# A change to a kernel

A Trainium2 kernel in Tile. Each change is traced through the code before it is run; then its result is given, and at the end why.

## The inputs

From the reference program:

~~~python
D_MODEL = 1024
BATCH = 1
SEQ = 1024
DEPTH = 1
PLE_DIM = 256
RMS_EPS = 1e-6
RET_HEADS = 8
RET_HEAD_DIM = 64
RET_WIDTH = RET_HEADS * RET_HEAD_DIM
RET_CHUNK = 128
RET_GN_EPS = 1e-5
ROPE_BASE = 10000.0
RWKV_HEADS = 8
RWKV_HEAD_DIM = 64
RWKV_WIDTH = RWKV_HEADS * RWKV_HEAD_DIM
DECAY_LORA = 64
AAA_LORA = 64
GATE_LORA = 128
RWKV_GN_EPS = 64e-5
L2_EPS = 1e-12
PEER_HEADS = 8
PEER_N_KEYS = 128
PEER_N_EXPERTS = PEER_N_KEYS * PEER_N_KEYS
PEER_QUERY_DIM = 256
PEER_HALF = PEER_QUERY_DIM // 2
PEER_TOPK = 16
PEER_TOKEN_BLOCK = 128
RET_SIZES = (RET_WIDTH, RET_WIDTH, RET_WIDTH, RET_WIDTH)
RWKV_SIZES = (RWKV_WIDTH, RWKV_WIDTH, RWKV_WIDTH, DECAY_LORA, AAA_LORA, GATE_LORA)
GATE_SIZES = (D_MODEL, D_MODEL)
RET_COLS = sum(RET_SIZES)
RWKV_COLS = sum(RWKV_SIZES)
GATE_COLS = sum(GATE_SIZES)
IN_COLS = RET_COLS + RWKV_COLS + GATE_COLS
kernel_name = 'hybrid_retention_rwkv7_peer_block'
~~~

The reference program's inputs, by name, type and shape:

~~~text
x: float32 [1, 1024, 1024]
p: float32 [1, 1, 1024, 256]
g_mix: float32 [1, 1024]
w_in: float32 [1, 1024, 5888]
ret_gn_g: float32 [1, 512]
rwkv_mu: float32 [1, 1792]
rwkv_w0: float32 [1, 512]
rwkv_w_up: float32 [1, 64, 512]
rwkv_a0: float32 [1, 512]
rwkv_a_up: float32 [1, 64, 512]
rwkv_g_up: float32 [1, 128, 512]
rwkv_k_k: float32 [1, 512]
rwkv_k_a: float32 [1, 512]
rwkv_r_k: float32 [1, 8, 64]
rwkv_gn_g: float32 [1, 512]
rwkv_gn_b: float32 [1, 512]
w_ret_br: float32 [1, 512, 1024]
w_rwkv_br: float32 [1, 512, 1024]
w_o: float32 [1, 1024, 1024]
g_ffn: float32 [1, 1024]
w_pq: float32 [1, 1024, 2048]
peer_sub_keys: float32 [1, 8, 2, 128, 128]
peer_u: float32 [1, 16384, 1024]
peer_v: float32 [1, 16384, 1024]
g_ple: float32 [1, 1024]
w_ple_gate: float32 [1, 1024, 1024]
w_ple_up: float32 [1, 256, 1024]
g_final: float32 [1024]
~~~

## The kernel

This version passes the check below. Parts that the changes do not touch are left out, as marked.

~~~python
import math
from contextlib import ExitStack
import numpy as np
import concourse.bass as bass
import concourse.tile as tile
from concourse import mybir
F32 = mybir.dt.float32
F16 = mybir.dt.float16
F32R = mybir.dt.float32r
BF16 = mybir.dt.bfloat16
I32 = mybir.dt.int32
U32 = mybir.dt.uint32
AF = mybir.ActivationFunctionType
ALU = mybir.AluOpType
AX = mybir.AxisListType
PSUM = bass.MemoryType.PSUM
P = 128
D = 1024
S = 1024
T = 256
NB = T // 128
NC = T // 64
NP = S // T
KAPPA = math.exp(-0.5)
LOWEST = -3.0e38
RET0, RWKV0, GATE0 = 0, 2048, 3840
def _blockdiag(b):
    z = np.zeros((128, 128), np.float32)
    z[:64, :64] = b
    z[64:, 64:] = b
    return z
def make_consts():
    parts, off = [], {}
    def add(name, a):
        off[name] = (sum(p.shape[1] for p in parts), a.shape[1])
        parts.append(np.ascontiguousarray(a, np.float32))
    i = np.arange(128)
    t = np.arange(64)
    one = np.ones((64, 64), np.float32)
    add("ident", np.eye(128))
    add("iota", np.tile(np.arange(128)[None], (128, 1)))
    persistent = sum(p.shape[1] for p in parts)
    gam = 1.0 - 2.0 ** (-5.0 - np.arange(8))
    add("rdec", np.repeat(gam ** 128, 64).reshape(4, 128).T)
    add("i2", np.vstack([np.eye(64)] * 2))
    add("bones", _blockdiag(one))
    add("hsel", np.repeat(np.eye(2), 64, 0))
    add("cent", _blockdiag(np.eye(64) - 1.0 / 64))
    add("scanm", np.tile((np.arange(256) % 64 != 0)[None], (128, 1)))
    def lvl(l):
        return ((t[:, None] // (2 * l) == t[None, :] // (2 * l))
                & (t[:, None] % (2 * l) >= l) & (t[None, :] % (2 * l) < l)).astype(np.float32)
    masks = sum(p.shape[1] for p in parts)
    add("causT", i[:, None] <= i[None, :])
    lt = (t[None, :] < t[:, None])
    add("mAM", np.vstack([np.hstack([one, lt])] * 2))
    le = (t[:, None] <= t[None, :])
    add("mBN", np.vstack([np.hstack([one, le])] * 2))
    add("mBase", np.vstack([np.hstack([one, one]), np.hstack([one, le])]))
    for l in (1, 2, 4, 8, 16, 32):
        add(f"lvl{l}", _blockdiag(lvl(l)))
# ... lines 62 to 69 left out
    rot = cs.transpose(0, 1, 3, 2, 4).reshape(S, 4 * 256).astype(f4)
    return np.concatenate(parts, 1), off, (persistent, masks), rot
VEC = [("g_mix", 8), ("g_ffn", 8), ("g_ple", 8), ("rwkv_mu", 14), ("rwkv_w0", 4), ("rwkv_a0", 4),
       ("rwkv_k_k", 4), ("rwkv_k_a", 4), ("rwkv_r_k", 4), ("rwkv_gn_g", 4), ("rwkv_gn_b", 4)]
VOFF = {}
# ... lines 75 to 78 left out
NVEC = _o
def bcast_rows(ap, n):
    return bass.AP(tensor=ap.tensor, offset=ap.offset, ap=[[0, P], [1, n]])
class Builder:
    def __init__(self, ctx, tc, ins, out, off, npers, dbg=None):
        self.ctx, self.tc, self.nc = ctx, tc, tc.nc
        self.i, self.out, self.off, (self.npers, self.nmask) = ins, out, off, npers
        self.dbg = dbg or {}
        self.uid = 0
        self.ph = "s"
    def nm(self, s):
        self.uid += 1
        return f"{self.ph}.{s}_{self.uid}"
    def dump(self, key, ap, dst_slice=None):
        if key in self.dbg:
            d = self.dbg[key]
            self.nc.sync.dma_start(d if dst_slice is None else dst_slice(d), ap)
    def setup(self):
        nc, tc = self.nc, self.tc
        self.q = nc.scalar if self.cfg["mq"] else nc.sync
        self.cp = self.ctx.enter_context(tc.tile_pool(name="cp", bufs=1))
        cp = self.cp
        self.cpers = cp.tile([P, self.npers], F32, name="cpers")
        self.q.dma_start(self.cpers, self.i["c_misc"][:, :self.npers])
        self.ident = self.cpers[:, 0:128]
        self.iota = self.cpers[:, 128:256]
        self.iota16 = cp.tile([P, 16], F16, name="iota16")
        nc.vector.tensor_copy(self.iota16, self.iota[:, 0:16])
        self.iota8 = cp.tile([P, 128, 8], BF16, name="iota8")
        nc.vector.tensor_copy(self.iota8, self.iota[:, :, None].to_broadcast([P, 128, 8]))
        self.vt = cp.tile([P, NVEC], F32, name="vt")
        self.rw_state = cp.tile([64, 4, 128], F32, name="rw_state")
        self.ret_state = cp.tile([P, 4, 128], F32, name="ret_state")
        nc.vector.memset(self.rw_state, 0.0)
        nc.vector.memset(self.ret_state, 0.0)
        self.omu = cp.tile([P, 14], F32, name="omu")
        self.zlast = cp.tile([P, 14], F32, name="zlast")
        nc.vector.memset(self.zlast, 0.0)
        self.oka = cp.tile([P, 4], F32, name="oka")
        self.x1d = tc.dram_tile([S, D], F32, name="x1d")
        self.h2d = tc.dram_tile([S, D], F32, name="h2d")
        self.idsd = tc.dram_tile([S, 128], I32, name="idsd")
        self.gated = tc.dram_tile([S, 128], F32, name="gated")
        self.wd = tc.dram_tile([S, 128], F32, name="wd")
        self.x2d = tc.dram_tile([S, D], F32, name="x2d")
# ... lines 124 to 128 left out
        self.skd = tc.dram_tile([P, 16, 128], F32, name="skd")
        self.ijd = tc.dram_tile([P, 2, S], F32, name="ijd")
    def v(self, name, k=0):
        c = VOFF[name] + k
        return self.vt[:, c:c + 1]
    def const(self, name):
        o, n = self.off[name]
        if o >= self.nmask:
            return self.cmask[:, o - self.nmask:o - self.nmask + n]
        return self.cmix[:, o - self.npers:o - self.npers + n]
    def open_mixers(self):
        nc, tc = self.nc, self.tc
        mctx = self.mctx = ExitStack()
        def pool(name, bufs, **kw):
            return mctx.enter_context(tc.tile_pool(name=name, bufs=bufs, **kw))
        self.mc = pool("mc", 1)
        self.wk = pool("wk", 2)
        self.ps = pool("psmm", 4, space=PSUM)
        self.pt = self.pf
        self.pb = (2, 2, 2)
        self.stm = 0
        ncols = self.i["c_misc"].shape[1]
        self.cmix = self.mc.tile([P, self.nmask - self.npers], F32, name="cmix")
        self.q.dma_start(self.cmix, self.i["c_misc"][:, self.npers:self.nmask])
        self.cmask = self.mc.tile([P, ncols - self.nmask], BF16, name="cmask")
# ... lines 154 to 172 left out
        for k in range(2):
            RB1 = mc.tile([P, NC, 256], F32, name=f"RB1_{k}")
            RB2 = mc.tile([P, NC, 256], F32, name=f"RB2_{k}")
            for t in (RB1, RB2):
                nc.gpsimd.memset(t[:, :, 0:128], 0.0)
                nc.vector.tensor_copy(t[:, :, 128:192], i2[:, None, :].to_broadcast([P, NC, 64]))
            self.opsets.append((RB1, RB2))
        skr = self.i["peer_sub_keys"][0].rearrange("h c k d -> k (h c) d")
        for q in range(4):
# ... lines 182 to 187 left out
            st = self.st([P, 4, 128], "M")
            nc.scalar.copy(st.rearrange("p a b -> p (a b)"), pt)
            self.q.dma_start(self.skd[:, q * 4:q * 4 + 4, :], st)
    def flat(self, name):
        ap = self.i[name]
        n = 1
        for s_ in ap.shape:
            n *= s_
        return bass.AP(tensor=ap.tensor, offset=ap.offset, ap=[[1, n]])
    def mm(self):
        return self.ps.tile([P, 512], F32, tag="mm", name=self.nm("mm"), bufs=self.pb[0])
    def pr(self):
        return self.ps.tile([P, 512], F32, tag=f"pr{self.stm}", name=self.nm("pr"), bufs=self.pb[1])
    def st(self, shape, tag, dtype=F32):
        return self.wk.tile(shape, dtype, tag=f"{tag}{self.stm}", name=self.nm(tag), bufs=1)
    def pf(self):
        return self.ps.tile([P, 512], F32, tag="pf", name=self.nm("pf"), bufs=self.pb[2])
    def weights(self, src):
        nc, wp = self.nc, self.wp
        kc, n = src.shape[0] // P, src.shape[1]
        size, braw, bhi = self.wcfg
        step = min(kc, size // n)
        out = []
        for k0 in range(0, kc, step):
            raw = wp.tile([P, size], F32, tag="raw", name=self.nm("raw"), bufs=braw)
            hi = wp.tile([P, size], F32R, tag="whi", name=self.nm("whi"), bufs=bhi)
            lo = wp.tile([P, size], F32R, tag="wlo", name=self.nm("wlo"), bufs=bhi)
            rv, hv, lv = (t[:, :step * n].rearrange("p (k n) -> p k n", k=step) for t in (raw, hi, lo))
            nc.sync.dma_start(rv, src[k0 * P:(k0 + step) * P, :].rearrange("(k p) n -> p k n", p=P))
            with self.tc.high_priority():
                nc.scalar.copy(hv, rv)
                nc.vector.tensor_sub(lv, rv, hv)
            out += [(hv[:, k], lv[:, k]) for k in range(step)]
        return out
    def plain(self, src):
        kc, n = src.shape[0] // P, src.shape[1]
        size, bufs = self.wcfg[:2]
        step = min(kc, size // n)
        out = []
        for k0 in range(0, kc, step):
            raw = self.wp.tile([P, size], F32, tag="raw", name=self.nm("raw"), bufs=bufs)
            rv = raw[:, :step * n].rearrange("p (k n) -> p k n", k=step)
            self.nc.sync.dma_start(rv, src[k0 * P:(k0 + step) * P, :].rearrange("(k p) n -> p k n", p=P))
            out += [rv[:, k] for k in range(step)]
        return out
    def mm4(self, out, terms):
        for j, (l, r) in enumerate(terms):
            self.nc.tensor.matmul(out, l, r, start=(j == 0), stop=(j == len(terms) - 1))
    def mm3(self, out, terms):
        n = len(terms)
        for j, (lh, ll, rh, rl) in enumerate(terms):
            self.nc.tensor.matmul(out, lh, rh, start=(j == 0), stop=False)
            self.nc.tensor.matmul(out, lh, rl, start=False, stop=False)
            self.nc.tensor.matmul(out, ll, rh, start=False, stop=(j == n - 1))
    def rstd(self, x, eps=1e-6, n=D):
        nc, pool = self.nc, self.npool
        junk = pool.tile([P, D], BF16, tag="stage", name=self.nm("junk"), bufs=3 if pool is self.h1 else 1)
        st = pool.tile([P, 2], F32, tag="st", name=self.nm("st"), bufs=4)
        nc.scalar.activation(junk, x, AF.Square, accum_out=st[:, 0:1])
        nc.vector.tensor_scalar(st[:, 0:1], st[:, 0:1], 1.0 / n, eps, op0=ALU.mult, op1=ALU.add)
        self.rsqrt(st[:, 1:2], st[:, 0:1], pool=pool)
        return st[:, 1:2]
    def rsqrt(self, y, x, wide=None, pool=None):
        V = self.nc.vector
        n = x.shape[-1]
        t = pool.tile([P, n], F32, tag=f"rsq{n}", name=self.nm("rsq"), bufs=2) if pool else self.st([P, n], f"rsq{n}")
        V.tensor_scalar(y.bitcast(I32), x.bitcast(I32), -0.5, 1597463007.0, op0=ALU.mult, op1=ALU.add)
        for step in range(3):
            V.tensor_mul(t, x, y)
            V.scalar_tensor_tensor(t, t, -0.5, y, op0=ALU.mult, op1=ALU.mult)
            if wide is None or step < 2:
                V.scalar_tensor_tensor(y, t, 1.5, y, op0=ALU.add, op1=ALU.mult)
            else:
                sh = list(wide.shape)
                V.scalar_tensor_tensor(wide, t[:, :, None].to_broadcast(sh), 1.5, y[:, :, None].to_broadcast(sh),
                                       op0=ALU.add, op1=ALU.mult)
    def to_T(self, xs, gname, hi, lo):
        nc = self.nc
        for kc in range(8):
            pt = self.mm()[:, :T]
            for tb in range(NB):
                nc.tensor.transpose(pt[:, tb * 128:(tb + 1) * 128], xs[tb][:, kc * 128:(kc + 1) * 128], self.ident)
            g = self.v(gname, kc)
            nc.scalar.activation(hi[:, kc, :], pt, AF.Copy, scale=g)
            nc.vector.scalar_tensor_tensor(lo[:, kc, :], pt, g, hi[:, kc, :], op0=ALU.mult, op1=ALU.subtract)
    def project(self, t0, n):
        self.ph = f"P{t0}"
        nc, h1 = self.nc, self.h1
        self.t0, self.n = t0, n
        self.chunk = n if n <= 512 else n // 2
        hT = [h1.tile([P, 8, n], F32R, tag=f"hT{k}", name=self.nm("hT")) for k in range(2)]
        self.rgn = h1.tile([P, 512], F32, tag="rgn", name=self.nm("rgn"))
        self.q.dma_start(self.rgn, bcast_rows(self.flat("ret_gn_g"), 512))
        self.lora = h1.tile([P, 512], F32, tag="lora", name=self.nm("lora"))
        self.q.dma_start(self.lora[0:64], self.i["rwkv_w_up"][0])
        self.q.dma_start(self.lora[64:128], self.i["rwkv_a_up"][0])
        self.gup = h1.tile([P, 512], F32, tag="gup", name=self.nm("gup"))
        self.q.dma_start(self.gup, self.i["rwkv_g_up"][0])
        for b2 in range(n // T):
            xs = []
            for tb in range(NB):
                self.stm = tb
                x = self.st([P, D], "FQ")
                r0 = t0 + b2 * T + tb * 128
                self.q.dma_start(x, self.i["x"][0, r0:r0 + 128, :])
                r = self.rstd(x)
# ... lines 294 to 297 left out
    def columns(self, w):
        for c0 in range(0, self.n, self.chunk):
            tt = slice(c0, c0 + self.chunk)
            pz = self.mm()[:, :self.chunk]
            self.mm3(pz, [(*w[kc], self.hT[0][:, kc, tt], self.hT[1][:, kc, tt]) for kc in range(8)])
            yield slice(self.t0 + c0, self.t0 + c0 + self.chunk), pz
    def stage(self, bufs=3):
        return self.h1.tile([P, 512], F32, tag="stage", name=self.nm("stage"), bufs=bufs)
    def project_rwkv(self):
        self.ph = f"Pw{self.t0}"
# ... lines 308 to 340 left out
    def project_gates(self, cts):
        self.ph = f"Pg{self.t0}"
        nc = self.nc
        w_in = self.i["w_in"][0]
        for ct in cts:
            w = self.weights(w_in[:, GATE0 + ct * 128:GATE0 + ct * 128 + 128])
            for tt, pz in self.columns(w):
                o = self.stage()[:, :self.chunk]
                nc.scalar.activation(o, pz, AF.Sigmoid)
                self.q.dma_start(self.gd[ct % 8, :, ct // 8, tt], o)
    def project_ret(self, cts):
        self.ph = f"Pr{self.t0}"
        nc, wk, hT = self.nc, self.wk, self.hT
        w_in = self.i["w_in"][0]
        for ct in cts:
            w = self.weights(w_in[:, ct * 256:ct * 256 + 256])
            cs = slice(ct * 256, ct * 256 + 256)
            for tb in range(self.n // 128):
# ... lines 359 to 363 left out
                if ct < 4:
                    rt = self.h1.tile([P, 2, 128], F32, tag="rot", name=self.nm("rot"), bufs=2)
# ... lines 366 to 382 left out
    def retention(self, hf):
        self.ph = f"T{hf}"
        nc = self.nc
        R = self.ret_state
        for tb in range(NB):
# ... lines 388 to 453 left out
    def rwkv(self, hf):
        for p in range(4):
            self.rwkv_pair(hf, p)
    def rwkv_pair(self, hf, p):
        self.ph = f"R{hf}{p}"
# ... lines 459 to 461 left out
        V = nc.vector
        tt = slice(hf * T, hf * T + T)
        def wT(tag):
            return self.st([P, T], tag)
        def c3(ap):
            return ap.rearrange("p (c t) -> p c t", c=NC)
        def load(j, tag):
            t = wT(tag)
            self.q.dma_start(t, self.zsd[j, p, :, tt])
            return t
        zr, zk, zv, cs, a = (load(j, t) for j, t in enumerate(("zr", "zkk", "zvv", "cs", "aa")))
        V.tensor_tensor_scan(cs, self.const("scanm"), cs, 0.0, op0=ALU.mult, op1=ALU.add)
        E = self.st([P, NC, 65], "E")
# ... lines 475 to 490 left out
        k2 = wT("t1")
# ... lines 492 to 500 left out
        ST = self.st([P, NC + 1, 2, 64], "ST")
# ... lines 502 to 510 left out
        PC = self.st([64, 2, NC], "PC")
        nc.scalar.copy(PC.rearrange("p h c -> p (h c)"), pc[0:64, :2 * NC])
        FQ = self.rwkv_group(self.opsets[p % 2])
# ... lines 514 to 526 left out
        Y = wT("t1")
        nc.scalar.copy(Y, pY)
        self.dump("orwkv", Y, lambda d: d[p * 128:p * 128 + 128, tt])
        po = self.pr()[:, :T]
        nc.tensor.matmul(po, self.const("cent"), Y, start=True, stop=True)
        oc = wT("t2")
        nc.scalar.copy(oc, po)
        sq = wT("t1")
        nc.scalar.activation(sq, po, AF.Square)
# ... lines 536 to 538 left out
        V.tensor_mul(oc, oc, load(5, "zkk"))
        self.dump("yrwkv", oc, lambda d: d[p * 128:p * 128 + 128, tt])
        self.q.dma_start(self.yd[:, 4 + p, tt], oc)
    def head_rsqrt(self, sq, op, guard, scale=1.0):
        nc = self.nc
        pn = self.pr()
        for tb in range(NB):
# ... lines 546 to 552 left out
        for tb in range(NB):
# ... lines 554 to 557 left out
    def rwkv_group(self, ops):
        nc = self.nc
        RB1, RB2 = ops
        V = nc.vector
        def g4(tag):
            return self.st([P, NC, 128], tag)
        def bc(m, n):
            return m[:, None, :].to_broadcast([P, n, 128])
        def j4(t):
            return t.rearrange("p (j n) -> p j n", j=NC)
        M, LT, AM, BN = g4("M"), g4("LT"), g4("AM"), g4("BN")
        for half in range(2):
            p1, p2 = self.pr(), self.pr()
            sl = slice(half * 2, half * 2 + 2)
            for j in range(2):
                c = half * 2 + j
                nc.tensor.matmul(p1[:, j * 256:j * 256 + 256], RB2[:, c, 0:128], RB1[:, c, :], start=True, stop=True)
                nc.tensor.matmul(p2[:, j * 256:j * 256 + 256], RB1[:, c, 0:128], RB2[:, c, :], start=True, stop=True)
# ... lines 576 to 579 left out
            V.tensor_mul(BN[:, sl], q2[:, :, 128:256], bc(self.const("mBN"), 2))
            nc.scalar.copy(LT[:, sl], q2[:, :, 0:128])
        V.tensor_add(M, M, bc(self.ident, NC))
        for l in (2, 4, 8, 16, 32):
            X = g4("X")
# ... lines 585 to 587 left out
            MT = g4("MT")
            pt = self.pr()
            for j in range(NC):
                nc.tensor.transpose(pt[:, j * 128:j * 128 + 128], M[:, j], self.ident)
            nc.scalar.copy(MT.rearrange("p j n -> p (j n)"), pt)
            V.tensor_mul(X, j4(px), bc(self.const(f"lvl{l}"), NC))
            pm = self.pr()
# ... lines 595 to 600 left out
        Z = BN
        nc.scalar.copy(Z.rearrange("p j n -> p (j n)"), pz)
        FQ = self.st([P, 2, NC, 128], "FQ")
        r = [slice(0, 64), slice(64, 128)]
        for h in range(2):
            pb = self.pr()
# ... lines 607 to 612 left out
    def branches(self, u):
        self.ph = f"M{u}"
        nc, big = self.nc, self.big
        t0, n = self.cfg["mf"][u]
        yT = big.tile([P, 8, n], F32, tag="yT", name=self.nm("yT"))
        self.q.dma_start(yT, self.yd[:, :, t0:t0 + n])
        mT = big.tile([P, 8, n], F32, tag="mT", name=self.nm("mT"))
        wr, ww = self.i["w_ret_br"][0], self.i["w_rwkv_br"][0]
        for dt in range(8):
            dc = slice(dt * 128, dt * 128 + 128)
            sg = big.tile([P, 2, n], F32, tag="sg", name=self.nm("sg"), bufs=2)
            self.q.dma_start(sg, self.gd[dt, :, :, t0:t0 + n])
            w = self.plain(wr[:, dc]) + self.plain(ww[:, dc])
            for b in range(2):
# ... lines 627 to 631 left out
    def w_out(self, u, mT):
        self.ph = f"O{u}"
        nc, big = self.nc, self.big
        t0, n = self.cfg["mf"][u]
        wo = self.i["w_o"][0]
        xs = []
        for tb in range(n // 128):
            x = big.tile([P, D], F32, tag=f"x1_{tb}", name=self.nm("x1"))
            self.q.dma_start(x, self.i["x"][0, t0 + tb * 128:t0 + tb * 128 + 128, :])
            xs.append(x)
        for ct in range(4):
            cs = slice(ct * 256, ct * 256 + 256)
            w = self.plain(wo[:, cs])
            for tb in range(n // 128):
                tt = slice(tb * 128, tb * 128 + 128)
                po = self.mm()[:, :256]
                self.mm4(po, [(mT[:, kc, tt], w[kc]) for kc in range(8)])
                nc.vector.tensor_add(xs[tb][:, cs], xs[tb][:, cs], po)
        for tb in range(n // 128):
            self.dump("x1", xs[tb], lambda d: d[t0 + tb * 128:t0 + tb * 128 + 128, :])
        return xs
    def norm2(self, u, xs):
        self.ph = f"N{u}"
        nc, big = self.nc, self.big
        V = nc.vector
        t0, n = self.cfg["mf"][u]
        hT = big.tile([P, 8, n], F32, tag="h2T" if n <= T else "yT", name=self.nm("h2T"))
        for tb in range(n // 128):
            rows = slice(t0 + tb * 128, t0 + tb * 128 + 128)
            self.q.dma_start(self.x1d[rows, :], xs[tb])
            r = self.rstd(xs[tb])
            h2 = big.tile([P, D], F32, tag="row", name=self.nm("h2"))
# ... lines 664 to 673 left out
    def queries(self, u, hT):
        self.ph = f"F{u}"
        nc, big = self.nc, self.big
        t0, n = self.cfg["mf"][u]
        w_pq = self.i["w_pq"][0]
        for h in range(8):
            sk = big.tile([P, 2, 128], F32, tag="sk", name=self.nm("sk"), bufs=2)
            self.q.dma_start(sk, self.skd[:, 2 * h:2 * h + 2, :])
            qs = []
            for c in range(2):
# ... lines 684 to 687 left out
                qT = big.tile([P, n], F32, tag="qT", name=self.nm("qT"), bufs=3 if n <= T else 2)
                nc.scalar.copy(qT, pq)
                qs.append(qT)
            for b in range(0, n // 128, 2):
# ... lines 692 to 696 left out
                sc = big.tile([P, 2, 2, 128], F32, tag="sc", name=self.nm("sc"), bufs=2)
                nc.scalar.copy(sc, pS)
                b0 = t0 // 128 + b
                self.q.dma_start(self.scd[b0:b0 + 2, :, h].rearrange("b p c n -> p b c n"), sc)
    def choose(self, b):
        self.ph = f"S{b}"
        tv = self.sel.tile([P, 8, 2, 16], F32, tag="tv", name=self.nm("tv"), bufs=1)
        ti = self.sel.tile([P, 8, 2, 16], U32, tag="ti", name=self.nm("ti"), bufs=1)
        for h in range(0, 8, 2):
            sc = self.sel.tile([P, 2, 2, 128], F32, tag="oh", name=self.nm("sc"), bufs=2)
            self.q.dma_start(sc, self.scd[b, :, h:h + 2])
            for k in range(2):
                for c in range(2):
                    self.top16(tv[:, h + k, c, :], ti[:, h + k, c, :], sc[:, k, c, :])
        self.select(b, tv, ti)
    def top16(self, v, i, s):
        V = self.nc.vector
        V.max(v[:, 0:8], s)
        V.max_index(i[:, 0:8], v[:, 0:8], s)
        V.match_replace(s, v[:, 0:8], s, LOWEST)
        V.max(v[:, 8:16], s)
        V.max_index(i[:, 8:16], v[:, 8:16], s)
    BOXES = [(0, 1, 16), (1, 3, 8), (4, 4, 4), (8, 8, 1)]
    cfg = dict(nv=5, parts=((0, 256), (256, 768)), mq=0, vq=1, wp1=(512, 4, 4), mf=((0, 256), (256, 256), (512, 512)), wp2=(1024, 4, 0), nu=3,
               order="[0 w R0 r T0 g ] { M0 O0 N0 F0 } [1 w S0 S1 R1 r T1 R2 D0 g T2 D1 ] "
                     "{ M1 O1 N1 F1 | R3 T3 M2 S2 O2 N2 S3 F2 }",
               later=("D2 S4 D3 S5", "D4 D5 S6 S7", "G6 G7", ""), dense=3)
    def select(self, b, tv, ti):
        self.ph = f"S{b}"
        nc, wk = self.nc, self.sel
        V = nc.vector
        def t(tag, dt, shape=(8, 16)):
            return wk.tile([P, *shape], dt, tag=tag, name=self.nm(tag), bufs=2 if tag == "oh" else 1)
        cand = t("oh", F32, (8, 64))
        o = 0
        for i0, ni, nj in self.BOXES:
            sh = [P, 8, ni, nj]
            V.tensor_add(cand[:, :, o:o + ni * nj].rearrange("p h (i j) -> p h i j", i=ni),
                         tv[:, :, 0, i0:i0 + ni, None].to_broadcast(sh), tv[:, :, 1, None, 0:nj].to_broadcast(sh))
            o += ni * nj
        tih = t("tih", F16, (8, 2, 16))
        V.tensor_copy(tih, ti)
# ... lines 739 to 743 left out
        V.tensor_scalar(m, bp, 3, None, op0=ALU.logical_shift_right)
        V.tensor_scalar(n, bp, 2, None, op0=ALU.logical_shift_right)
# ... lines 746 to 752 left out
        V.scalar_tensor_tensor(m, n, 15.0, m, op0=ALU.add, op1=ALU.add)
        V.tensor_tensor(m, bp, m, op=ALU.bitwise_and)
        V.tensor_copy(rank[:, 1], m)
        ijf = t("ijf", F32, (2, 8, 16))
        sh = [P, 4, 16, 16]
        i16 = self.iota16[:, None, None, :].to_broadcast(sh)
        for c in range(2):
            for hh in (slice(0, 4), slice(4, 8)):
                oh = t("oh", F32, (8, 64)).rearrange("p a b -> p (a b)").bitcast(F16)
                oh = oh.rearrange("p (h k n) -> p h k n", h=4, k=16)
                V.tensor_tensor(oh, rank[:, c, hh, :, None].to_broadcast(sh), i16, op=ALU.is_equal)
                V.tensor_mul(oh, oh, tih[:, hh, c, None, :].to_broadcast(sh))
                for w in (8, 4, 2):
                    V.tensor_add(oh[:, :, :, 0:w], oh[:, :, :, 0:w], oh[:, :, :, w:2 * w])
                V.tensor_add(ijf[:, c, hh, :], oh[:, :, :, 0], oh[:, :, :, 1])
        ijf = ijf.rearrange("p c h k -> p c (h k)")
        gt, s8 = t("gt", F32), t("s8", F32, (2, 8))
        V.tensor_sub(gt, bv, bv[:, :, 0:1].to_broadcast([P, 8, 16]))
        nc.scalar.activation(gt, gt, AF.Exp)
        V.tensor_reduce(s8[:, 0], gt, axis=AX.X, op=ALU.add)
        V.reciprocal(s8[:, 1], s8[:, 0])
        V.tensor_mul(gt, gt, s8[:, 1, :, None].to_broadcast([P, 8, 16]))
        ids = t("ids", I32, (128,))
        V.scalar_tensor_tensor(ids, ijf[:, 0], 128.0, ijf[:, 1], op0=ALU.mult, op1=ALU.add)
        pt = self.pt()[:, :256]
        for j in range(2):
            nc.tensor.transpose(pt[:, j * 128:j * 128 + 128], ijf[:, j, :], self.ident)
        ijT = t("ijT", F32, (2, 128))
        nc.scalar.copy(ijT.rearrange("p a b -> p (a b)"), pt)
        rows = slice(b * 128, b * 128 + 128)
        self.q.dma_start(self.idsd[rows, :], ids)
        self.q.dma_start(self.gated[rows, :], gt.rearrange("p h k -> p (h k)"))
        self.q.dma_start(self.ijd[:, :, rows], ijT)
        self.dump("ids", ids, lambda d: d[rows, :])
        self.dump("gates", gt.rearrange("p h k -> p (h k)"), lambda d: d[rows, :])
    def open_dots(self, n):
        up = ExitStack()
        self.up = up.enter_context(self.tc.tile_pool(name=self.nm("up"), bufs=1, side="right"))
        self.nu = n
        return up
    def dots(self, b, direct=False):
        self.ph = f"D{b}"
        nc, up = self.nc, self.up
        V = nc.vector
        rows = slice(b * 128, b * 128 + 128)
        def t128(tag, dt=F32, bufs=1):
            return up.tile([P, 128], dt, tag=tag, name=self.nm(tag), bufs=bufs)
        ids, gt = t128("u_ids", I32), t128("u_gt")
        self.q.dma_start(ids, self.idsd[rows, :])
        self.q.dma_start(gt, self.gated[rows, :])
        h2 = up.tile([P, D], F32, tag="u_h2", name=self.nm("u_h2"), bufs=1)
        self.q.dma_start(h2, self.h2d[rows, :])
        act = t128("u_act")
        table = self.i["peer_u"][0]
        for k in range(128):
            u = up.tile([P, D], F32, tag="u", name=self.nm("u"), bufs=self.nu)
            nc.gpsimd.indirect_dma_start(out=u, out_offset=None, in_=table,
                                         in_offset=bass.IndirectOffsetOnAxis(ap=ids[:, k:k + 1], axis=0))
            V.scalar_tensor_tensor(u, u, 1.0, h2, op0=ALU.mult, op1=ALU.mult, accum_out=act[:, k:k + 1])
        self.dump("act", act, lambda d: d[rows, :])
        t = t128("u_t", bufs=1)
        nc.scalar.activation(t, act, AF.Square)
        V.tensor_scalar(t, t, 0.044715, 1.0, op0=ALU.mult, op1=ALU.add)
        V.tensor_mul(t, t, act)
        nc.scalar.activation(t, t, AF.Tanh, scale=math.sqrt(2.0 / math.pi))
        V.scalar_tensor_tensor(t, t, 1.0, act, op0=ALU.add, op1=ALU.mult)
        V.scalar_tensor_tensor(t, t, 0.5, gt, op0=ALU.mult, op1=ALU.mult)
        self.dump("w", t, lambda d: d[rows, :])
        if not direct:
            self.q.dma_start(self.wd[rows, :], t)
            return
        self.ph = f"G{b}"
        table = self.i["peer_v"][0]
        x = up.tile([P, D], F32, tag="u_h2", name=self.nm("u_x"), bufs=1)
        self.q.dma_start(x, self.x1d[rows, :])
        for k in range(128):
            u = up.tile([P, D], F32, tag="u", name=self.nm("v"), bufs=self.nu)
            nc.gpsimd.indirect_dma_start(out=u, out_offset=None, in_=table,
                                         in_offset=bass.IndirectOffsetOnAxis(ap=ids[:, k:k + 1], axis=0))
            V.scalar_tensor_tensor(x, u, t[:, k:k + 1], x, op0=ALU.mult, op1=ALU.add)
        self.q.dma_start(self.x2d[rows, :], x)
        self.dump("x2", x, lambda d: d[rows, :])
    def open_values(self):
        vc = ExitStack()
        e = vc.enter_context
        self.wl = e(self.tc.tile_pool(name="wl", bufs=1))
        self.vp = e(self.tc.tile_pool(name="vp", bufs=2))
        self.pacc = e(self.tc.tile_pool(name="pacc", bufs=4, space=PSUM))
        self.pw = e(self.tc.tile_pool(name="pw", bufs=3, space=PSUM))
        self.pt = lambda: self.pw.tile([P, 512], F32, tag="pw", name=self.nm("pt"))
        return vc
    def keys(self, q):
        self.ph = f"W{q}"
        nc, vp = self.nc, self.vp
        V = nc.vector
        t0 = q * 256
        ijf = vp.tile([P, 2, 256], F32, tag="x", name=self.nm("ijf"), bufs=1)
        self.q.dma_start(ijf, self.ijd[:, :, t0:t0 + 256])
        ij = vp.tile([P, 2, 256], BF16, tag="ij", name=self.nm("ij"))
        V.tensor_copy(ij, ijf)
        w3 = vp.tile([P, 3, 256], BF16, tag="w3", name=self.nm("w3"))
        pt = self.pw.tile([P, 512], F32, tag="pw", name=self.nm("pwT"))
        for tb in range(2):
            w = vp.tile([P, 128], F32, tag="w", name=self.nm("w"))
            self.q.dma_start(w, self.wd[t0 + tb * 128:t0 + tb * 128 + 128, :])
            nc.tensor.transpose(pt[:, tb * 128:tb * 128 + 128], w, self.ident)
        rest = vp.tile([P, 256], F32, tag="rest", name=self.nm("rest"), bufs=1)
        nc.scalar.copy(rest, pt[:, :256])
        for k in range(3):
            V.tensor_copy(w3[:, k], rest)
            if k < 2:
                V.tensor_sub(rest, rest, w3[:, k])
        return ij, w3
    def build(self, q, half, kw):
        self.ph = f"W{q}"
        nc, vp = self.nc, self.vp
        V = nc.vector
        ij, w3 = kw
        W = self.wl.tile([P, 64, 256], F32, tag=f"W{half}", name=self.nm("W"))
        for t8 in range(0, 256, 8):
            A = vp.tile([P, 128, 8], BF16, tag="A", name=self.nm("A"))
            B = vp.tile([P, 3, 64, 8], BF16, tag="B", name=self.nm("B"))
            one = vp.tile([P, 64, 8], BF16, tag="one", name=self.nm("one"), bufs=1)
            pw = self.pw.tile([P, 512], F32, tag="pw", name=self.nm("pw"))
            tt = slice(t8, t8 + 8)
            V.tensor_tensor(A, self.iota8, ij[:, None, 0, tt].to_broadcast([P, 128, 8]), op=ALU.is_equal)
            V.tensor_tensor(one, self.iota8[:, half * 64:half * 64 + 64],
                            ij[:, None, 1, tt].to_broadcast([P, 64, 8]), op=ALU.is_equal)
            for k in range(3):
                V.tensor_mul(B[:, k], one, w3[:, None, k, tt].to_broadcast([P, 64, 8]))
            for t in range(8):
                for k in range(3):
                    nc.tensor.matmul(pw[:, t * 64:t * 64 + 64], A[:, :, t], B[:, k, :, t], start=(k == 0), stop=(k == 2))
            nc.scalar.copy(W[:, :, tt].rearrange("p j t -> p t j"), pw.rearrange("p (t j) -> p t j", t=8))
        return W
    def stream(self, q, half, W, acc):
        self.ph = f"V{q}"
        nc, vp = self.nc, self.vp
        table = self.i["peer_v"][0].rearrange("(a b) d -> a b d", b=128)
        for jj in range(64):
            j = half * 64 + jj
            v = vp.tile([P, D], F32, tag="v", name=self.nm("v"), bufs=self.cfg["nv"])
            nc.sync.dma_start(v, table[:, j, :])
            for tb in range(2):
                for n in range(2):
                    nc.tensor.matmul(acc[tb][n], W[:, jj, tb * 128:tb * 128 + 128], v[:, n * 512:n * 512 + 512],
                                     start=(j == 0), stop=(j == 127))
    def values(self):
        V, nc, vp = self.nc.vector, self.nc, self.vp
        self.q = nc.scalar if self.cfg["vq"] else nc.sync
        kw = self.keys(0)
        W = [self.build(0, h, kw) for h in range(2)]
        nq = self.cfg["dense"]
        for q in range(nq):
            for step in self.cfg["later"][q].split():
                if step[0] == "S":
                    self.choose(int(step[1:]))
                else:
                    self.dots(int(step[1:]), step[0] == "G")
            acc = [[self.pacc.tile([P, 512], F32, tag="acc", name=self.nm("acc")) for _ in range(2)] for _ in range(2)]
            self.stream(q, 0, W[0], acc)
            if q < nq - 1:
                kw = self.keys(q + 1)
                W[0] = self.build(q + 1, 0, kw)
            self.stream(q, 1, W[1], acc)
            if q < nq - 1:
                W[1] = self.build(q + 1, 1, kw)
            self.ph = f"V{q}"
            for tb in range(2):
                rows = slice(q * 256 + tb * 128, q * 256 + tb * 128 + 128)
                for n in range(2):
                    cols = slice(n * 512, n * 512 + 512)
                    x = vp.tile([P, 512], F32, tag="x", name=self.nm("x"), bufs=1)
                    self.q.dma_start(x, self.x1d[rows, cols])
                    V.tensor_add(x, x, acc[tb][n])
                    self.q.dma_start(self.x2d[rows, cols], x)
                    self.dump("x2", x, lambda d: d[rows, cols])
    def open_tail(self):
        c = ExitStack()
        e = c.enter_context
        self.open_weights(c, "wp3", 1024, 3, 3)
        self.big = e(self.tc.tile_pool(name="tbig", bufs=2))
        self.npool = self.wk = e(self.tc.tile_pool(name="twk", bufs=2))
        self.ps = e(self.tc.tile_pool(name="tps", bufs=4, space=PSUM))
        self.pb = (8, 0, 0)
        self.gfin = self.wk.tile([P, D], F32, tag="gfin", name="gfin", bufs=1)
        self.q.dma_start(self.gfin, bcast_rows(self.flat("g_final"), D))
        return c
    def tail(self, hf):
        self.ph = f"L{hf}"
        nc, big, wk = self.nc, self.big, self.wk
        V = nc.vector
        t0 = hf * T
        wg, wu = self.i["w_ple_gate"][0], self.i["w_ple_up"][0]
        hT = [big.tile([P, 8, T], F32R, tag=f"hT{k}", name=self.nm("h3T")) for k in range(2)]
        pT = [big.tile([P, 2, T], F32R, tag=f"pT{k}", name=self.nm("pT")) for k in range(2)]
        x2s, xn, pps = [], [], []
        for tb in range(NB):
            rows = slice(t0 + tb * 128, t0 + tb * 128 + 128)
            x = wk.tile([P, D], F32, tag="x2", name=self.nm("x2"), bufs=4)
            self.q.dma_start(x, self.x2d[rows, :])
            r = self.rstd(x)
            n = wk.tile([P, D], F32, tag="xn", name=self.nm("xn"), bufs=4)
            V.tensor_scalar(n, x, r, None, op0=ALU.mult)
            pp = wk.tile([P, 256], F32, tag="pp", name=self.nm("pp"), bufs=4)
# ... lines 958 to 962 left out
        for kc in range(2):
            pt = self.mm()[:, :T]
            for tb in range(NB):
                nc.tensor.transpose(pt[:, tb * 128:tb * 128 + 128], pps[tb][:, kc * 128:kc * 128 + 128], self.ident)
            nc.scalar.copy(pT[0][:, kc, :], pt)
            V.tensor_sub(pT[1][:, kc, :], pt, pT[0][:, kc, :])
        for ct in range(4):
            cs = slice(ct * 256, ct * 256 + 256)
            w, wq = self.weights(wg[:, cs]), self.weights(wu[:, cs])
            for tb in range(NB):
                tt = slice(tb * 128, tb * 128 + 128)
                po = self.mm()[:, :256]
                self.mm3(po, [(hT[0][:, kc, tt], hT[1][:, kc, tt], *w[kc]) for kc in range(8)])
                pu = self.mm()[:, :256]
                self.mm3(pu, [(pT[0][:, kc, tt], pT[1][:, kc, tt], *wq[kc]) for kc in range(2)])
                sg = wk.tile([P, 256], F32, tag="sg", name=self.nm("sg"))
                nc.scalar.activation(sg, po, AF.Sigmoid)
                V.tensor_mul(sg, sg, pu)
                V.tensor_add(x2s[tb][:, cs], x2s[tb][:, cs], sg)
        for tb in range(NB):
            rows = slice(t0 + tb * 128, t0 + tb * 128 + 128)
            r = self.rstd(x2s[tb])
            o = wk.tile([P, D], F32, tag="o", name=self.nm("o"))
            V.scalar_tensor_tensor(o, x2s[tb], r, self.gfin, op0=ALU.mult, op1=ALU.mult)
            self.q.dma_start(self.out[0, rows, :], o)
    def open_weights(self, ctx, name, size, raw, hi, side="left"):
        self.wcfg = (size, raw, hi)
        self.wp = ctx.enter_context(self.tc.tile_pool(name=name, bufs=2, side=side))
    def open_part(self):
        h1 = ExitStack()
        self.npool = self.h1 = h1.enter_context(self.tc.tile_pool(name=self.nm("h1"), bufs=1, side="right"))
        self.open_weights(h1, self.nm("wp1"), *self.cfg["wp1"], "right")
        return h1
    def open_big(self):
        bg = ExitStack()
        self.npool = self.big = bg.enter_context(self.tc.tile_pool(name=self.nm("big"), bufs=1, side="right"))
        return bg
    def mixers(self):
        up = self.open_dots(self.cfg["nu"])
        self.sel = up.enter_context(self.tc.tile_pool(name="sel", bufs=1, side="right"))
        self.open_mixers()
        mT, xs, h2T = {}, {}, {}
        for step in self.cfg["order"].split():
            op, k = step[0], int(step[1:] or 0)
            if op == "[":
                pools = self.open_part()
                self.project(*self.cfg["parts"][k])
            elif op in "{|":
                if op == "{":
                    outer = ExitStack()
                    self.open_weights(outer, self.nm("wp2"), *self.cfg["wp2"], "right")
                else:
                    pools.close()
                pools = self.open_big()
# ... lines 1017 to 1038 left out
            elif op == "S":
                self.choose(k)
            else:
                self.dots(k)
        self.mctx.close()
        return up
    def run(self):
        self.setup()
        up = self.mixers()
        vc = self.open_values()
        self.values()
        vc.close()
        tl = self.open_tail()
        for hf in range(NP):
            self.tail(hf)
        tl.close()
        up.close()
_INS = ["x", "p", "g_mix", "w_in", "ret_gn_g", "rwkv_mu", "rwkv_w0", "rwkv_w_up", "rwkv_a0", "rwkv_a_up", "rwkv_g_up",
        "rwkv_k_k", "rwkv_k_a", "rwkv_r_k", "rwkv_gn_g", "rwkv_gn_b", "w_ret_br", "w_rwkv_br", "w_o", "g_ffn", "w_pq",
        "peer_sub_keys", "peer_u", "peer_v", "g_ple", "w_ple_gate", "w_ple_up", "g_final"]
def kernel(**inputs):
# ... lines 1060 to 1066 left out
    for name, a in given.items():
        arrays[f"in_{name}_dram"] = a
        ins[name] = nc.dram_tensor(f"in_{name}_dram", a.shape, mybir.dt.from_np(a.dtype), kind="ExternalInput").ap()
    out = nc.dram_tensor("out_0_dram", (1, S, D), F32, kind="ExternalOutput").ap()
# ... lines 1071 to 1076 left out
~~~

## The check

Each version is built for the chip and then run in the instruction-level simulator with its race detector on. The run must end, and the outputs must be finite and agree with the reference within bounds. A version can fail by a data race, a semaphore race, a deadlock, NaN or inf, wrong values, a read of memory that it has not written, or a refusal by the build. The simulator fills memory that was never written with NaN and refuses most reads of bytes that still belong to an earlier tile. Tile gives a tile its slot at its first write; tiles of one tag take their slots in the order in which the code first writes them, while other ready work may be reordered; a deadlock over slots is found when the kernel is built. The race detector takes semaphore waits and drains, with what follows from them, as order. Queue order serves between TensorE's matmuls and transposes, except in the row-tile case below; on another engine it does not order a compute instruction's write after an earlier compute instruction's read, whatever the distance. It also counts as data races, when nothing orders them, two engines on one PSUM bank and 32-partition quadrant, reads included; two matmuls from different row tiles of one tiling mode into one bank and quadrant; and two Pool instructions in which different Q7 cores both read or both write the same 16 partitions, the cores being counted from each operand's start partition. A wait on an engine's compute instruction covers its earlier compute instructions. Most reads of SBUF or PSUM bytes last written under another tensor's name are refused, padding included.

## Change 1, to the kernel above

~~~diff
--- before.py
+++ after.py
@@ -104,8 +104,9 @@
         self.iota = self.cpers[:, 128:256]
         self.iota16 = cp.tile([P, 16], F16, name="iota16")
         nc.vector.tensor_copy(self.iota16, self.iota[:, 0:16])
-        self.iota8 = cp.tile([P, 128, 8], BF16, name="iota8")
-        nc.vector.tensor_copy(self.iota8, self.iota[:, :, None].to_broadcast([P, 128, 8]))
+        G = self.cfg["group"]
+        self.iotag = cp.tile([P, 128, G], BF16, name="iotag")
+        nc.vector.tensor_copy(self.iotag, self.iota[:, :, None].to_broadcast([P, 128, G]))
         self.vt = cp.tile([P, NVEC], F32, name="vt")
         self.rw_state = cp.tile([64, 4, 128], F32, name="rw_state")
         self.ret_state = cp.tile([P, 4, 128], F32, name="ret_state")
@@ -717,10 +718,11 @@
         V.max(v[:, 8:16], s)
         V.max_index(i[:, 8:16], v[:, 8:16], s)
     BOXES = [(0, 1, 16), (1, 3, 8), (4, 4, 4), (8, 8, 1)]
-    cfg = dict(nv=5, parts=((0, 256), (256, 768)), mq=0, vq=1, wp1=(512, 4, 4), mf=((0, 256), (256, 256), (512, 512)), wp2=(1024, 4, 0), nu=3,
+    cfg = dict(nv=5, parts=((0, 256), (256, 768)), mq=0, vq=1, wp1=(512, 4, 4), mf=((0, 256), (256, 256), (512, 256), (768, 256)), wp2=(1024, 4, 0), nu=3,
+               group=16, units=((0, 384), (384, 384), (768, 256)), ju=((0, 32), (32, 32), (64, 32), (96, 32)),
                order="[0 w R0 r T0 g ] { M0 O0 N0 F0 } [1 w S0 S1 R1 r T1 R2 D0 g T2 D1 ] "
-                     "{ M1 O1 N1 F1 | R3 T3 M2 S2 O2 N2 S3 F2 }",
-               later=("D2 S4 D3 S5", "D4 D5 S6 S7", "G6 G7", ""), dense=3)
+                     "{ M1 O1 N1 F1 R3 T3 M2 O2 N2 S2 F2 M3 O3 N3 S3 F3 } D2",
+               later=("D3 S4 S5", "D4 D5 S6 S7", "D6 D7"))
     def select(self, b, tv, ti):
         self.ph = f"S{b}"
         nc, wk = self.nc, self.sel
@@ -835,91 +837,102 @@
     def open_values(self):
         vc = ExitStack()
         e = vc.enter_context
-        self.wl = e(self.tc.tile_pool(name="wl", bufs=1))
+        self.wl = e(self.tc.tile_pool(name="wl", bufs=2))
         self.vp = e(self.tc.tile_pool(name="vp", bufs=2))
-        self.pacc = e(self.tc.tile_pool(name="pacc", bufs=4, space=PSUM))
-        self.pw = e(self.tc.tile_pool(name="pw", bufs=3, space=PSUM))
+        self.pacc = e(self.tc.tile_pool(name="pacc", bufs=6, space=PSUM))
+        self.pw = e(self.tc.tile_pool(name="pw", bufs=2, space=PSUM))
         self.pt = lambda: self.pw.tile([P, 512], F32, tag="pw", name=self.nm("pt"))
         return vc
-    def keys(self, q):
-        self.ph = f"W{q}"
+    def keys(self, u):
+        self.ph = f"W{u}"
         nc, vp = self.nc, self.vp
         V = nc.vector
-        t0 = q * 256
-        ijf = vp.tile([P, 2, 256], F32, tag="x", name=self.nm("ijf"), bufs=1)
-        self.q.dma_start(ijf, self.ijd[:, :, t0:t0 + 256])
-        ij = vp.tile([P, 2, 256], BF16, tag="ij", name=self.nm("ij"))
+        t0, n = self.cfg["units"][u]
+        ijf = vp.tile([P, 2, n], F32, tag="x", name=self.nm("ijf"), bufs=1)
+        self.q.dma_start(ijf, self.ijd[:, :, t0:t0 + n])
+        ij = vp.tile([P, 2, n], BF16, tag="ij", name=self.nm("ij"))
         V.tensor_copy(ij, ijf)
-        w3 = vp.tile([P, 3, 256], BF16, tag="w3", name=self.nm("w3"))
+        w3 = vp.tile([P, 3, n], BF16, tag="w3", name=self.nm("w3"))
         pt = self.pw.tile([P, 512], F32, tag="pw", name=self.nm("pwT"))
-        for tb in range(2):
+        for tb in range(n // 128):
             w = vp.tile([P, 128], F32, tag="w", name=self.nm("w"))
             self.q.dma_start(w, self.wd[t0 + tb * 128:t0 + tb * 128 + 128, :])
             nc.tensor.transpose(pt[:, tb * 128:tb * 128 + 128], w, self.ident)
-        rest = vp.tile([P, 256], F32, tag="rest", name=self.nm("rest"), bufs=1)
-        nc.scalar.copy(rest, pt[:, :256])
+        rest = vp.tile([P, n], F32, tag="rest", name=self.nm("rest"), bufs=1)
+        nc.scalar.copy(rest, pt[:, :n])
         for k in range(3):
             V.tensor_copy(w3[:, k], rest)
             if k < 2:
                 V.tensor_sub(rest, rest, w3[:, k])
         return ij, w3
-    def build(self, q, half, kw):
-        self.ph = f"W{q}"
+    def build(self, u, k, kw):
+        self.ph = f"W{u}"
         nc, vp = self.nc, self.vp
         V = nc.vector
         ij, w3 = kw
-        W = self.wl.tile([P, 64, 256], F32, tag=f"W{half}", name=self.nm("W"))
-        for t8 in range(0, 256, 8):
-            A = vp.tile([P, 128, 8], BF16, tag="A", name=self.nm("A"))
-            B = vp.tile([P, 3, 64, 8], BF16, tag="B", name=self.nm("B"))
-            one = vp.tile([P, 64, 8], BF16, tag="one", name=self.nm("one"), bufs=1)
+        n = self.cfg["units"][u][1]
+        j0, nj = self.cfg["ju"][k]
+        W = self.wl.tile([P, nj, n], F32, tag="W", name=self.nm("W"))
+        G = self.cfg["group"]
+        for g0 in range(0, n, G):
+            A = vp.tile([P, 128, G], BF16, tag="A", name=self.nm("A"))
+            B = vp.tile([P, 3, nj, G], BF16, tag="B", name=self.nm("B"))
+            one = vp.tile([P, nj, G], BF16, tag="one", name=self.nm("one"))
             pw = self.pw.tile([P, 512], F32, tag="pw", name=self.nm("pw"))
-            tt = slice(t8, t8 + 8)
-            V.tensor_tensor(A, self.iota8, ij[:, None, 0, tt].to_broadcast([P, 128, 8]), op=ALU.is_equal)
-            V.tensor_tensor(one, self.iota8[:, half * 64:half * 64 + 64],
-                            ij[:, None, 1, tt].to_broadcast([P, 64, 8]), op=ALU.is_equal)
-            for k in range(3):
-                V.tensor_mul(B[:, k], one, w3[:, None, k, tt].to_broadcast([P, 64, 8]))
-            for t in range(8):
+            tt = slice(g0, g0 + G)
+            V.tensor_tensor(A, self.iotag, ij[:, None, 0, tt].to_broadcast([P, 128, G]), op=ALU.is_equal)
+            V.tensor_tensor(one, self.iotag[:, j0:j0 + nj],
+                            ij[:, None, 1, tt].to_broadcast([P, nj, G]), op=ALU.is_equal)
+            V.tensor_mul(B, one[:, None].to_broadcast([P, 3, nj, G]),
+                         w3[:, :, None, tt].to_broadcast([P, 3, nj, G]))
+            for t in range(G):
                 for k in range(3):
-                    nc.tensor.matmul(pw[:, t * 64:t * 64 + 64], A[:, :, t], B[:, k, :, t], start=(k == 0), stop=(k == 2))
-            nc.scalar.copy(W[:, :, tt].rearrange("p j t -> p t j"), pw.rearrange("p (t j) -> p t j", t=8))
+                    nc.tensor.matmul(pw[:, t * nj:t * nj + nj], A[:, :, t], B[:, k, :, t], start=(k == 0), stop=(k == 2))
+            nc.scalar.copy(W[:, :, tt].rearrange("p j t -> p t j"), pw[:, :G * nj].rearrange("p (t j) -> p t j", t=G))
         return W
-    def stream(self, q, half, W, acc):
-        self.ph = f"V{q}"
+    def stream(self, u, k, W, acc):
+        self.ph = f"V{u}"
         nc, vp = self.nc, self.vp
         table = self.i["peer_v"][0].rearrange("(a b) d -> a b d", b=128)
-        for jj in range(64):
-            j = half * 64 + jj
+        j0, nj = self.cfg["ju"][k]
+        for jj in range(nj):
+            j = j0 + jj
             v = vp.tile([P, D], F32, tag="v", name=self.nm("v"), bufs=self.cfg["nv"])
             nc.sync.dma_start(v, table[:, j, :])
-            for tb in range(2):
-                for n in range(2):
-                    nc.tensor.matmul(acc[tb][n], W[:, jj, tb * 128:tb * 128 + 128], v[:, n * 512:n * 512 + 512],
+            for tb in range(len(acc)):
+                for h in range(2):
+                    nc.tensor.matmul(acc[tb][h], W[:, jj, tb * 128:tb * 128 + 128], v[:, h * 512:h * 512 + 512],
                                      start=(j == 0), stop=(j == 127))
+    def later(self, steps):
+        for step in steps.split():
+            if step[0] == "S":
+                self.choose(int(step[1:]))
+            else:
+                self.dots(int(step[1:]), step[0] == "G")
     def values(self):
         V, nc, vp = self.nc.vector, self.nc, self.vp
         self.q = nc.scalar if self.cfg["vq"] else nc.sync
-        kw = self.keys(0)
-        W = [self.build(0, h, kw) for h in range(2)]
-        nq = self.cfg["dense"]
-        for q in range(nq):
-            for step in self.cfg["later"][q].split():
-                if step[0] == "S":
-                    self.choose(int(step[1:]))
-                else:
-                    self.dots(int(step[1:]), step[0] == "G")
-            acc = [[self.pacc.tile([P, 512], F32, tag="acc", name=self.nm("acc")) for _ in range(2)] for _ in range(2)]
-            self.stream(q, 0, W[0], acc)
-            if q < nq - 1:
-                kw = self.keys(q + 1)
-                W[0] = self.build(q + 1, 0, kw)
-            self.stream(q, 1, W[1], acc)
-            if q < nq - 1:
-                W[1] = self.build(q + 1, 1, kw)
-            self.ph = f"V{q}"
-            for tb in range(2):
-                rows = slice(q * 256 + tb * 128, q * 256 + tb * 128 + 128)
+        units, nk = self.cfg["units"], len(self.cfg["ju"])
+        work = [(u, k) for u in range(len(units)) for k in range(nk)]
+        kw, W = {0: self.keys(0)}, {}
+        for i in range(2):
+            W[i] = self.build(*work[i], kw[0])
+        for i, (u, k) in enumerate(work):
+            if k == 0:
+                self.later(self.cfg["later"][u])
+                acc = [[self.pacc.tile([P, 512], F32, tag="acc", name=self.nm("acc")) for _ in range(2)]
+                       for _ in range(units[u][1] // 128)]
+            self.stream(u, k, W.pop(i), acc)
+            if i + 2 < len(work):
+                u2, k2 = work[i + 2]
+                if u2 not in kw:
+                    kw[u2] = self.keys(u2)
+                W[i + 2] = self.build(u2, k2, kw[u2])
+            if k < nk - 1:
+                continue
+            self.ph = f"V{u}"
+            for tb in range(units[u][1] // 128):
+                rows = slice(units[u][0] + tb * 128, units[u][0] + tb * 128 + 128)
                 for n in range(2):
                     cols = slice(n * 512, n * 512 + 512)
                     x = vp.tile([P, 512], F32, tag="x", name=self.nm("x"), bufs=1)
~~~

### Trace

1. Hunks in order.
 - Setup: `iota8` [P,128,8] becomes `iotag` [P,128,G] with G = 16, in pool `cp`.
 - `cfg`: `mf` has four units of 256. New keys are `group`, `units` and `ju`. `order` and `later` are rewritten, and `dense` is dropped.
 - Pools: `wl` has bufs 2, `pacc` 6 and `pw` 2.
 - `keys`: width n; touches `ijd`, `wd`, and tags `x`, `ij`, `w3`, `w`, `rest`, `pw`.
 - `build`: tag `W` is [P,nj,n]; A, B and `one` are regrouped, and the three multiplies become one.
 - `stream`: j0 and nj come from `ju`, and the acc list is of variable length.
 - `values`: a flat `work` list with a look-ahead of two; `later` becomes a method.

2. Setup. `iotag` takes 128·16·2 = 4096 B, up from 2048 B. It is written by `tensor_copy` from `self.iota`, and the printed readers in `build` use the new name. The values 0..127 are exact in BF16. The mixer-phase space total cannot be formed, since `open_mixers` and others are partly left out. Growth there is 2 KiB, while the old 512-wide unit's tiles shrink: `yT` and `mT` fall from 16 KiB to 8 KiB each.

3. `mf` and `order`. Units 2 and 3 cover tokens 512..767 and 768..1023. `norm2` takes tag `h2T` because n <= T, as units 0 and 1 already do.
 - M2 needs R2/T2, which are done in part 1. M3 comes after R3 and T3.
 - S2 and S3 read `scd` blocks 2 and 3, which F1 writes (tokens 256..511). F1 precedes both.
 - D2 follows S2 and comes after `}`. It uses `up`, opened at the start of `mixers` and returned still open.
 The handling of `}` is in left-out lines of `mixers`, but the old order also had steps after a `}`. The order of the mixer steps holds.

4. Pools in the values phase. PSUM: 6 `acc` + 2 `pw` = 8 banks of 2 KiB, exactly the eight there are. SBUF: W is 32·384·4 = 49152 B, twice = 98304 B; before it was two tiles of 64·256·4 = 65536 B, so 131072 B. The total falls by 32 KiB. Growth in `vp`:
 - A: +4096 B
 - `one`: +1024 B
 - `x`: +1024 B
 - `ij`: +1024 B
 - `w3`: +1536 B
 - `rest`: +512 B
 B is 3·32·16·2 = 3072 B, unchanged. That is about 9 KiB of growth against 32 KiB saved, so this phase gets smaller.

5. `build` shapes. The matmul writes `pw[:, t*32:t*32+32]`. For t = 0 that is columns 0..31, for t = 7 it is 224..255, and for t = 15 it is 480..511, inside one bank of 512 fp32. Could a later t's `start` destroy an earlier result? Clearing touches bits and not data, and each t's three-matmul group finishes before the next opens, so no partial sum is lost. The copy reads 16·32 = 512 columns. For n = 384, g0 runs 0, 16, ..., 368, and the last slice is 368..383. For n = 256 it ends at 240..255.

6. The fused multiply. `one[:, None].to_broadcast([P, 3, nj, G])` and `w3[:, :, None, tt]` broadcast to the same shape, with three free dims. `select` already issues `tensor_tensor` with [P,4,16,16] and broadcast operands. All operands are BF16 in SBUF starting at partition 0, so the start quadrants match.

7. Slots of `W`. W[0] and W[1] fill both slots. At i = 0, `stream` reads W[0] before W[2] is first written; at i = 9, W[9] is read before W[11]. Can a slot cycle form? Each reuse waits only on a stream emitted earlier, so there is none. `acc`: unit 0 takes six banks. Unit 1's first write, at i = 4, waits on unit 0's `tensor_add`, emitted at the end of i = 3. Unit 2 takes four. No cycle there either.

8. `stream`. `ju` gives j = 0..31, 32..63, 64..95 and 96..127. `start` holds at j = 0 and `stop` at j = 127, once per unit and bank. The last tb slice is 256..383 within n = 384.

9. `keys` against `later`: who writes `wd` before each read? The writer is `self.q.dma_start(self.wd[rows, :], t)` in `dots(b)` when not direct. keys(0) covers t0 = 0, n = 384, blocks 0, 1 and 2. D0 and D1 run in part 1 and D2 at the end of `order`. `ijd` blocks 0..2 come from S0, S1 and S2. All of this is written.

10. The next `keys`. `work` = (0,0),(0,1),(0,2),(0,3),(1,0),...,(2,3), twelve entries.
 - i = 0: k == 0, so `later[0]` runs D3, S4, S5. Then `stream`, then build of work[2] = (0,2) with kw[0].
 - i = 1: work[3] = (0,3), kw[0] again.
 - i = 2: `u2, k2 = work[i + 2]` is (1,0). `if u2 not in kw` holds, so keys(1) runs with t0 = 384, n = 384.
 Its three trips read `wd` rows 384..511, 512..639 and 640..767, which are blocks 3, 4 and 5. D3 wrote block 3. Blocks 4 and 5 come from D4 and D5, which are in `later[1]`.

11. When does `later[1]` run? At `if k == 0`, `self.later(self.cfg["later"][u])` with u = 1, which is i = 4. That is two work items after keys(1) at i = 2. Could D4 have been issued elsewhere? `order` holds only D0, D1 and D2, and `later[0]` holds only D3. In the old schedule keys(1) needed blocks 2 and 3, with D2 and D3 in `later[0]`. The new unit of three blocks needs 4 and 5 as well. Could Tile move D4's write ahead? Dependencies come from traced order, so a write traced after the read is ordered behind it.

12. What those rows hold: `wd` is a `dram_tile` whose rows 512..767 nothing has written at that point, so they carry the NaN fill. The DMA brings them into `w`. `nc.tensor.transpose` then puts them in `pt`, `rest` and `w3` take them, and B becomes NaN even where `one` is 0, since 0·NaN is NaN. Matmuls spread this into W, then `acc` and `x2d`. `ijd` for blocks 4 and 5 is written by S4 and S5, so only the weights are missing.

13. The same at unit 2: i = 6 gives work[8] = (2,0), and keys(2) reads `wd` blocks 6 and 7. D6 and D7 are in `later[2]`, run at i = 8. This is a second instance, met later.

14. Weighing. Space, banks, slots, operand shapes and the mixer order show no fault in the printed lines. The read of `wd` rows 512..767 before D4 and D5 is certain on every schedule, and it breaks no ordering that the race detector would report, since Tile orders the later write. The build does not depend on DRAM contents. The bytes belong to `wd` itself and not to another tile, so what surfaces should be the NaN fill, reaching TensorE and then the output. An outright report of the unwritten read is the nearest alternative. The forecast is NaN.

Verdict before the run: it produces NaN or inf (chance of passing: 3 in 100).

### Result

The version produced NaN or inf.

~~~text
NonfiniteError: wd_79 has 16384 nan elements, 100%
~~~

## Trying a fix

Steps 10 to 12 found this: the 16384 NaN elements of wd_79 are one 128 by 128 block that keys(1) reads before D4 and D5. The repair must put every producer before its keys call, unit 2's D6 and D7 from step 13 included.

~~~diff
--- before.py
+++ after.py
@@ -723,5 +723,5 @@
                order="[0 w R0 r T0 g ] { M0 O0 N0 F0 } [1 w S0 S1 R1 r T1 R2 D0 g T2 D1 ] "
                      "{ M1 O1 N1 F1 R3 T3 M2 O2 N2 S2 F2 M3 O3 N3 S3 F3 } D2",
-               later=("D3 S4 S5", "D4 D5 S6 S7", "D6 D7"))
+               later=("D3 S4 S5 D4 D5", "S6 S7 D6 D7", ""))
     def select(self, b, tv, ti):
         self.ph = f"S{b}"
~~~

D3, D4 and D5 now run at i = 0, before keys(1) at i = 2; D6 and D7 run at i = 4, before keys(2) at i = 6. Each S still precedes its D, and the third entry stays as an empty string for u = 2. No tile or pool grows. What remains is a fault in the later units that the NaN hid, or a slot cycle from the new order; neither shows in the printed lines, so a pass is likely. Chance of passing: 90 in 100.

The patched version passed the check.

The run confirms that tracing D4 and D5 before `keys(1)`, and D6 and D7 before `keys(2)`, removes the NaN; it passed in the simulator, and the patched version was not run on a chip. The patch cures the fault and keeps the change. The third entry of `later` was "D6 D7" and is now empty. D4 and D5 are now traced before unit 0's first `stream`, and D6 and D7 before unit 1's; calls just before each `keys` would place them later.

## Why change 1 failed

The rule comes from the code and from how Tile orders: dependencies follow traced order, so a consumer must be traced after its producer. Before the change, `later[0]`, "D2 S4 D3 S5", completed blocks 2 and 3 before `keys(1)`, and `later[1]` put D4 and D5 before `keys(2)`. A chip would be harmed as well, because the weights for those tokens do not exist when loaded; it would use whatever the DRAM holds (not run).

The trace in hindsight. The forecast was right, by the real cause. Steps 10 and 11 decided it. Recounting upholds the 9216 B growth, the 32768 B saved, the eight banks and the `work` indices. Step 14 is false in "reaching TensorE and then the output": the message names the DRAM tile, so the check stopped on that data itself, and step 12's spread into W and `x2d` was not reported. Step 13's second instance follows from the code but no run showed it; the patched version mends it together with the first, so it was not tested alone. The patched version keeps the three units, the group of 16, the four 32-wide `ju` parts and the fused multiply, which settles those doubts in the simulator. Step 3 leaned on left-out lines of `mixers` for `}`.

To carry over. When a change enlarges the units of a look-ahead loop, list for each prefetch call the blocks it reads and the trip at which it runs, and check that the step writing each block is traced earlier.
